# A change to a kernel

A Trainium2 kernel in raw Bass. Each change is traced through the code before it is run; then its result is given, and at the end why.

## The inputs

From the reference program:

~~~python
D_MODEL = 1024
BATCH = 1
SEQ = 256
DEPTH = 2
N_A_LAYERS = DEPTH // 2
N_B_LAYERS = DEPTH - N_A_LAYERS
RMS_EPS = 1e-6
RET_HEADS = D_MODEL // 256
RET_QK_DIM = D_MODEL // RET_HEADS
RET_V_DIM = 2 * D_MODEL // RET_HEADS
RET_IN_WIDTH = 6 * D_MODEL
RET_CHUNK = 128
RET_ROT_BASE = 10000.0
GN_EPS = 1e-6
ATT_HEADS = 16
ATT_HEAD_DIM = D_MODEL // ATT_HEADS
DIL_GROUPS = ((128, 1), (512, 4), (2048, 16))
N_GROUPS = 3
ATT_BLOCK = 128
ROPE_THETA = 500000.0
ROPE_DIMS = ATT_HEAD_DIM // 4
Q_WIDTH = N_GROUPS * ATT_HEADS * ATT_HEAD_DIM
D_FF = 2816
CONV_WIDTH = 3
CTX_LEN = 256
GRID_W = 64
FN_GROUPS = 4
FN_GROUP_DIM = 128
FN_WIDTH = FN_GROUPS * FN_GROUP_DIM
DA_HEADS = 4
DA_HEAD_DIM = 64
DA_V_DIM = 2 * DA_HEAD_DIM
DA_QK_WIDTH = DA_HEADS * 2 * DA_HEAD_DIM
DA_V_WIDTH = DA_HEADS * DA_V_DIM
DA_Q_BLOCK = 128
NA_HEADS = 8
NA_HEAD_DIM = 64
NA_WIDTH = NA_HEADS * NA_HEAD_DIM
NA_ROWS = 8
NA_COLS = 16
NA_Q_BLOCK_W = 16
NA_K_BLOCK_W = 32
ROPE_THETA_2 = 10000.0
def setup_inputs(seed=0):
    out = dict(first_inputs(seed))
    for name, value in second_inputs(seed + 1).items():
        if name != "x":
            out[name + "_2"] = value
    return out
def setup_inputs(seed=0):
    import zlib
    import numpy as np
    out = dict(_drawn_inputs(seed))
    spreads = {}
    factors = {'ret_gn_gain': 2.711,
     'kv_norm': 3.669,
     'norm_ffn_post': 3.246,
     'ffn_conv_b': 3.187,
     'b_ada_2': 3.881,
     'g_mix_2': 8.0,
     'g_ffn_2': 8.0,
     'b_gate_2': 8.0,
     'lam_2': 8.0,
     'subln_g_2': 23.468,
     'rpb_2': 8.0,
     'conv_b_2': 8.0,
     'g_final_2': 8.172}
    for name, (base, spread) in spreads.items():
        noise = np.random.default_rng([zlib.crc32(name.encode()), seed]).standard_normal(out[name].shape)
        drawn = base * np.exp(spread * noise) if base else spread * noise
        out[name] = __import__('jax').numpy.asarray(drawn.astype(out[name].dtype))
    for name, factor in factors.items():
        out[name] = (out[name] * factor).astype(out[name].dtype)
    return out
~~~

## The kernel

This version passes the check below. Parts that the changes do not touch are left out, as marked.

~~~python
import math
from contextlib import ExitStack
import numpy as np
import concourse.bass as bass
from concourse import mybir
F32 = mybir.dt.float32
F32R = mybir.dt.float32r
ALU = mybir.AluOpType
ACT = mybir.ActivationFunctionType
AX = mybir.AxisListType
P = 128
TOK = 256
NT = TOK // P
D = 1024
KD = D // P
BANK = 512
# ... lines 17 to 21 left out
DEPTH = 2
RET_HEADS, RET_DK, RET_DV = 4, 256, 512
GROUPS, ATT_HEADS, HD = 3, 16, 64
# ... lines 25 to 27 left out
NA_HEADS = 8
GRID_W, NA_ROWS, NA_COLS = 64, 8, 16
ROWS = TOK // GRID_W
RPB_H, RPB_R = (2 * NA_ROWS - 1) * (2 * NA_COLS - 1), 2 * NA_COLS - 1
# ... lines 32 to 40 left out
    base, at = {}, 0
# ... lines 42 to 46 left out
    at, where = 0, {}
# ... lines 48 to 62 left out
DFT_FEATURES = NT * TOK
TAB2_W = DFT_FEATURES + 3 * P + 2 * NT * HD + GRID_W
# ... lines 65 to 118 left out
    def __init__(self, name, sem, step=1):
        self.name, self.sem, self.step, self.count = name, sem, step, {}
        self.counted = False
    def begin(self, do):
        self.do, self.n, self.reached = do, 0, {}
        self.units = self.rounded = self.fills = 0
        self.tail = None
    def mark(self, *events):
        self.n += self.step
        if not self.counted:
            for event in events:
                self.count[event] = self.n
        return self.sem, self.step
# ... lines 132 to 134 left out
    def at(self, event):
        return self.sem, (self.count[event] if self.counted else self.count.get(event, 0))
    def last(self):
        return self.sem, self.n
    def wait_ge(self, sem, value):
        if self.reached.get(id(sem), 0) < value:
            self.reached[id(sem)] = value
            self.do.wait_ge(sem, value)
# ... lines 143 to 160 left out
class Joined:
    def __init__(self, first, n, rest):
        self.first, self.n, self.rest = first, n, rest
    def tile(self, k, t):
        return self.first.tile(k, t) if k < self.n else self.rest.tile(k - self.n, t)
class Kernel:
# ... lines 167 to 169 left out
    def __init__(self, nc, ctx, dram):
        self.nc, self.dram = nc, dram
# ... lines 172 to 175 left out
        def two_views(name, width, here=(F32R, "r"), over=(F32, "f")):
            at = -(-nc.sbuf_base // 32) * 32
            first = sb(f"{name}_{here[1]}", width, here[0])
# ... lines 179 to 185 left out
        sb("aT", 2 * KD * TOK)
        self.row = sb("gain_row", D)[:, :]
        self.tab_r, self.tab = two_views("tables", max(TAB1_W, TAB2_W))
# ... lines 189 to 193 left out
        self.aT, self.aT_x = [Split(self.aT_two[:, 0, :, s, :], self.aT_two[:, 1, :, s, :]) for s in range(2)]
# ... lines 195 to 204 left out
        self.mod = sb("mod_cols", DEPTH * 48 * 2)[:, :].rearrange("p (l m s) -> p l m s", l=DEPTH, s=2)
        self.stat = sb("stats", 128)
        self.psum = ctx.enter_context(nc.psum_tensor("acc", [P, N_BANKS, BANK], F32))
        self.pe, self.act, self.dve, self.pool = [Front(n, sem(f"{n}_done")) for n in ("pe", "act", "dve", "pool")]
        self.sp = Front("sp", sem("sp_done"))
        self.w_hi, self.w_lo = sem("weight_hi_rounded"), sem("weight_lo_rounded")
        self.unit_in = [sem(f"unit_in_{i}") for i in range(self.SLOTS)]
        self.dma = {n: Front(n, sem(f"in_{n}"), 16) for n in ("x0", "x1", "hc", "cols", "tab", "tab2", "row", "rpb", "bias0",
                                                             "bias1", "lam", "kept", "out")}
        self.place, self.smalls, self.small_at = {}, {}, self.WARMS
        self.order, self.roundings = [], [0]
    def begin(self):
        self.free_banks, self.tenant, self.kept = list(range(N_BANKS)), {}, ()
    def at_r(self, offset, width):
        return self.arena_r[:, offset:offset + width]
    def at(self, offset, width):
        return self.arena[:, offset:offset + width]
# ... lines 222 to 227 left out
    def small(self, key, n=1):
        if key not in self.smalls:
# ... lines 230 to 247 left out
    def ps(self, key):
        b, n = self.place[key]
        if n == 1:
            return self.psum[:, b, :]
        return self.psum[:, b:b + 2, :].rearrange("p b n -> p (b n)")
def pe_bank(K, pe, key, n=1, bank=None):
# ... lines 254 to 262 left out
    K.place[key] = (bank, n)
    for b in range(bank, bank + n):
        before = ("free", K.tenant.get(b))
        if before in K.act.count:
            pe.wait_ge(*K.act.at(before))
        if before in K.dve.count:
            pe.wait_ge(*K.dve.at(before))
        K.tenant[b] = key
# ... lines 271 to 274 left out
def keep_banks(K, *banks):
    K.free_banks += list(K.kept)
    for b in banks:
        K.free_banks.remove(b)
    K.kept = banks
def sp_weights(K, sp):
    for i, unit in enumerate(K.order):
        if i >= K.SLOTS:
            sp.wait_ge(*K.pe.at(("unit", i - K.SLOTS)))
        sp.do.dma_start(K.ring_raw[:, K.slot(i)], K.dram["weights"][unit]).then_inc(K.unit_in[i % K.SLOTS], 16)
# ... lines 285 to 301 left out
def act_unit(K, act, n=1, ahead=None):
# ... lines 303 to 306 left out
def dve_unit(K, dve, n=1, ahead=None):
# ... lines 308 to 323 left out
    pe.do.matmul(out, a.hi, b.hi, start=start, stop=False)
    pe.do.matmul(out, a.hi, b.lo, start=False, stop=False)
# ... lines 326 to 328 left out
def pe_project(K, pe, s, x, n_k, chunks, ready, behind=None, early=False, between=None, banks=(None, None)):
    for c, units in enumerate(chunks):
        keys = [(s, c, t) for t in range(NT)]
        out = [pe_bank(K, pe, key, 1, bank) for key, bank in zip(keys, banks)]
        for u, unit in enumerate(units):
            i, w = pe_unit(K, pe, unit)
            k_here = min(4, n_k - 4 * u)
            for k in range(k_here):
                kk = 4 * u + k
                pe.wait_ge(*ready(kk))
                for t in range(NT):
                    events = []
                    if kk == n_k - 1:
                        events.append(("full", keys[t]))
                    if k == k_here - 1 and t == NT - 1:
                        events.append(("unit", i))
                    pe_products(pe, out[t], x.tile(kk, t), w[:, k * BANK:(k + 1) * BANK], kk == 0, kk == n_k - 1, events)
                if between and k % 2:
                    between(2 * u + k // 2)
            if early and u == 0 and behind:
                behind(c)
        if behind and not early:
            behind(c)
        for key in keys:
            give_bank(K, key)
def pe_wide(K, pe, s, x, n_k, base, ready, behind=None, first=None, between=None):
# ... lines 355 to 357 left out
    for span in spans:
# ... lines 359 to 362 left out
        for at, (n, k, t) in enumerate(steps):
            i, w = held[n]
            kk = 2 * span[n] + k
            if between and len(span) > 1 and 2 * at == len(steps):
                between()
            pe.wait_ge(*ready(kk))
# ... lines 369 to 382 left out
def pe_turn(K, pe, s, n_k, tile, ready, by_class=False):
    for n, k0 in enumerate(range(0, n_k, 2)):
        key = (s, "T", n)
        ps = pe_bank(K, pe, key)
# ... lines 387 to 401 left out
def act_turn(K, act, s, n_k, out, free=(), scale=None, shift=None, first=0):
# ... lines 403 to 405 left out
        key, hi = (s, "T", n), pair(out.hi, k0)
        act.wait_ge(*K.pe.at(("full", key)))
        ps = K.ps(key)
# ... lines 409 to 427 left out
def dve_turn(K, dve, s, n_k, out, free=(), scale=None, shift=None, first=0):
    for x in free:
        dve.wait_ge(*x)
    for n, k0 in list(enumerate(range(0, n_k, 2)))[first:]:
        key, hi, lo = (s, "T", n), pair(out.hi, k0), pair(out.lo, k0)
        ps = K.ps(key) if key in K.place else None
        if shift is not None:
            full = K.at(norm_at(s) + 2048 + (n % 2) * 2 * TOK, 2 * TOK)
            if n % 2:
# ... lines 437 to 440 left out
                dve.do.tensor_scalar(full[:, HALVES[0]], ps[:, HALVES[0]], scale(k0), shift(k0), ALU.mult,
                                     ALU.add).then_inc(*dve.mark())
                dve.do.tensor_scalar(full[:, HALVES[1]], ps[:, HALVES[1]], scale(k0 + 1), shift(k0 + 1), ALU.mult,
                                     ALU.add).then_inc(*dve.mark((s, "full", n), ("free", key)))
# ... lines 445 to 456 left out
EPSILONS = (D * EPS, EPS, P * SUBLN_EPS)
def dve_root(K, dve, key, n=1):
# ... lines 459 to 462 left out
def act_root(K, act, key, total, eps, ready):
# ... lines 464 to 466 left out
    act.do.activation(K.small((key, "root"), n), total, ACT.Sqrt,
                      bias=K.eps[:, EPSILONS.index(eps):EPSILONS.index(eps) + 1]).then_inc(*act.mark((key, "root")))
# ... lines 469 to 474 left out
def normed(K, s=None):
    return K.at(norm_at(s), NT * D).rearrange("p (t d) -> p t d", t=NT)
def dve_norm(K, dve, s, src, ready, free):
# ... lines 478 to 481 left out
    dve.do.tensor_tensor_reduce(out=xn[:, 0, :], in0=src[:, 0, :], in1=src[:, 0, :], scale=1.0, scalar=0.0, op0=ALU.mult,
                                op1=ALU.add, accum_out=K.small((s, "total", 0))).then_inc(*dve.mark((s, "square", 0)))
# ... lines 484 to 498 left out
def pe_norm_turn(K, pe, s, n_s=None):
    xn = normed(K, s)
    pe_turn(K, pe, n_s or s, KD, lambda t, k: xn[:, t, k * P:(k + 1) * P], lambda t: [K.dve.at((s, "xn", t))], s == "n_dil")
def lo_ready(K, s):
    return lambda k: K.dve.at((s, "lo", k // 2))
def everyone(K, event):
    return [K.pe.at(event), K.act.at(event), K.dve.at(event), K.pool.at(event)]
def pool_row(K, pool, s, src):
    pool.wait_for_all(K, (s, "start"))
    pool.do.dma_start(K.row, src.unsqueeze(0).to_broadcast([P, D])).then_inc(*K.dma["row"].mark((s, "row")))
ADA_GROUPS = 3
def act_cond(K, act):
    act.wait_ge(*K.dma["cols"].at("cols"))
    act.do.activation(K.cond, K.col("cond", 0, 16), ACT.Silu).then_inc(*act.mark("cond"))
def pe_fill(K, pe, count=1):
# ... lines 514 to 516 left out
        key = ("ada", group)
        ps = K.ps(key) if k else pe_bank(K, pe, key)
# ... lines 519 to 528 left out
def act_fill(K, act, count=1, ahead=None):
    act_unit(K, act, count, ahead)
    act.fills += count
def dve_fill(K, dve, count=1, ahead=None):
    for _ in range(count):
# ... lines 534 to 536 left out
        if k == KD - 1:
# ... lines 538 to 540 left out
            if ("kept", group - 1) in K.dma["kept"].count:
                dve.wait_ge(*K.dma["kept"].at(("kept", group - 1)))
# ... lines 543 to 550 left out
    key = ("ada_T", group)
    ps = pe_bank(K, pe, key)
# ... lines 553 to 558 left out
def dve_tail(K, dve):
# ... lines 560 to 563 left out
    key = ("ada_T", group)
    d = K.mod[:, l, 16 * g:16 * g + 16, :]
    dve.wait_ge(*K.pe.at(("full", key)))
    bias = K.col("b_ada", 48 * l + 16 * g, 16).rearrange("p (c j) -> p j c", j=4).unsqueeze(3).to_broadcast([P, 4, 4, 2])
    dve.do.tensor_tensor(d.rearrange("p (c j) s -> p j c s", j=4), K.ps(key)[:, 0:32].rearrange("p (j c s) -> p j c s", c=4, s=2),
                         bias, ALU.add).then_inc(*dve.mark(("free", key), ("mod", l, 2 * g), ("mod", l, 2 * g + 1)))
    if g != 1:
# ... lines 571 to 574 left out
        dve.do.scalar_tensor_tensor(d, d, 1.0, gain, ALU.add, ALU.mult).then_inc(*dve.mark(("mod", l, part)))
# ... lines 576 to 585 left out
def act_add_normed(K, act, s, t, scratch, free):
# ... lines 587 to 590 left out
        key = (s, "w", t, c)
# ... lines 592 to 595 left out
    act.do.activation(K.small((s, "total", t)), sums[:, 0:1], ACT.Identity, bias=sums[:, 1:2]).then_inc(*act.mark((s, "total", t)))
    act_root(K, act, (s, "post", t), K.small((s, "total", t)), D * EPS, act.last())
def dve_add_normed(K, dve, s, t, scratch):
# ... lines 599 to 601 left out
    dve.wait_ge(*K.dma["row"].at((s, "row")))
    for c in range(2):
        key, y = (s, "w", t, c), scratch[:, D + c * BANK:D + (c + 1) * BANK]
# ... lines 605 to 608 left out
        dve.do.scalar_tensor_tensor(xo, y, math.sqrt(D), xo, ALU.mult, ALU.add).then_inc(*dve.mark((s, "x", t)))
def act_own_norm(K, act, s, n, src, t, free):
# ... lines 611 to 618 left out
    act.do.activation(K.small(((n, t), "root")), total, ACT.Sqrt, scale=1 / D,
                      bias=K.small((n, "rest", t))).then_inc(*act.mark(((n, t), "root")))
def dve_own_norm(K, dve, s, n, src, t, free, gain=None):
# ... lines 622 to 626 left out
    dve.do.tensor_tensor_reduce(out=xn[:, t, right], in0=src[:, t, right], in1=src[:, t, right], scale=1 / D, scalar=EPS,
                                op0=ALU.mult, op1=ALU.add, accum_out=K.small((n, "rest", t))).then_inc(*dve.mark(((n, t), "rest")))
# ... lines 629 to 648 left out
    for key in keys:
# ... lines 650 to 654 left out
def pe_close_own(K, pe, s, n, x, n_k, base, ready, behind=None):
    pe_wide(K, pe, s, x, n_k, base, ready, behind)
    for t in range(NT):
        for key in wide_keys(s, t):
# ... lines 659 to 665 left out
        for key in wide_keys(s, t):
# ... lines 667 to 670 left out
def act_wide_units(K, act, s, n_k, behind=None, first=None, ahead=None):
# ... lines 672 to 679 left out
def dve_wide_units(K, dve, s, n_k, behind=None, first=None, ahead=None):
# ... lines 681 to 689 left out
def act_follow_own(K, act, s, n, src, scale, shift=None, columns=()):
# ... lines 691 to 693 left out
def dve_follow_own(K, dve, s, n, src, scale, shift=None, columns=()):
# ... lines 695 to 706 left out
def pe_ffn_up(K, pe, s, base, ready, behind):
    for j in range(FF_PAIRS):
        keys = [(s, "up", j, side) for side in range(2)]
        out = [pe_bank(K, pe, key) for key in keys]
        for u in range(2):
            i, w = pe_unit(K, pe, base + 2 * j + u)
            for k in range(4):
                kk = 4 * u + k
# ... lines 715 to 723 left out
        for key in keys:
            give_bank(K, key)
        behind(j)
def act_ffn_up(K, act, s, n_conv, tap, bias, weight, function, behind):
    act.wait_for_all(K, (s, "start"))
    for j in range(FF_PAIRS):
# ... lines 730 to 735 left out
        for f in range(2 * n_conv):
            key = (s, "up", j, f // 2)
            act.wait_ge(*K.pe.at(("full", key)))
            act.do.activation(cb[:, f * TOK:(f + 1) * TOK], K.ps(key)[:, (f % 2) * TOK:(f % 2 + 1) * TOK], ACT.Identity,
                              bias=bias(ff_tile(f, j)), scale=weight(tap, ff_tile(f, j))).then_inc(*act.mark((s, "tap", j, f // 2)))
# ... lines 741 to 780 left out
        key = (s, "up", j, 1)
# ... lines 782 to 809 left out
def pe_close_other(K, pe, s, n, x, n_k, base, ready, first=None):
# ... lines 811 to 813 left out
    def between():
# ... lines 815 to 818 left out
        for key in wide_keys(s, t):
# ... lines 820 to 822 left out
def act_ffn1(K, act, l, n, follow):
    s = f"ffn1_{l}"
    act.here((s, "start"))
    bias, weight = conv1(K, l)
# ... lines 827 to 872 left out
def act_close_other(K, act, s, n, n_k, follow, add, first=None):
# ... lines 874 to 884 left out
def dve_close_other(K, dve, s, n, n_k, follow, add, first=None):
# ... lines 886 to 918 left out
    ps = pe_bank(K, pe, key)
# ... lines 920 to 924 left out
def act_flip_chunk(K, act, key, dst, event, scale=1.0):
# ... lines 926 to 940 left out
        key = (s, "scores", h)
        ps = pe_bank(K, pe, key)
# ... lines 943 to 1048 left out
        key = (s, "scores", h)
# ... lines 1050 to 1055 left out
        key = (s, "values", h, t)
# ... lines 1057 to 1100 left out
GEMM_BANKS, O_BANKS = (4, 5), (6, 7)
# ... lines 1102 to 1116 left out
    at = DIL_WIDTH * (2 * (n % 2) + x)
    return (K.hc_flat, K.tab, K.row)[n // 2][:, at:at + DIL_WIDTH]
def dil_mask(K, t):
    at = DIL_MASK + DIL_WIDTH * t
# ... lines 1121 to 1152 left out
        ps = [pe_bank(K, pe, key) for key in keys]
        pe.wait_ge(*K.act.at((s, "k", 5, 1)))
        for g, (at, width) in enumerate(zip(DIL_AT, DIL_WIDTHS)):
# ... lines 1156 to 1162 left out
        for key in keys:
# ... lines 1164 to 1175 left out
        key = (s, "o", p // 2)
        ps = pe_bank(K, pe, key) if i % 4 == 0 else K.ps(key)
# ... lines 1178 to 1273 left out
def dve_dilated(K, dve, a, n, follow):
    s = "dil"
    dve.here((s, "start"))
    def rotate(name, c):
        for t in range(NT):
# ... lines 1279 to 1293 left out
            dve.do.tensor_tensor(o[:, :, hf:2 * hf], ta[:, :, hf:2 * hf], tb[:, :, 0:hf],
                                 ALU.add).then_inc(*dve.mark((s, name, "rot", c, t)))
# ... lines 1296 to 1347 left out
def pool_dilated(K, pool):
# ... lines 1349 to 1352 left out
    pool.do.dma_start(K.row, K.dram["norm_mix_post"][1].unsqueeze(0).to_broadcast([P, D])).then_inc(*K.dma["row"].mark((s, "row")))
# ... lines 1354 to 1358 left out
BIAS = 17408
ACC = 14336
GATE_BIAS = 2048
RPB_SPAN = (ROWS - 1) * RPB_R + GRID_W
# ... lines 1363 to 1374 left out
class Attention:
# ... lines 1376 to 1378 left out
        self.diff = kind == "diff"
        self.first, self.heads = (1, DA_HEADS) if self.diff else (4, NA_HEADS)
# ... lines 1381 to 1399 left out
    def near_e(self, K, i, x=None):
# ... lines 1401 to 1403 left out
    def bias(self, K, p, x):
        return K.at(NEAR_BIAS + 1024 * (p % 2) + 512 * x, 512)
    def raw_bias(self, K, h):
        at = TAB2_W + h * RPB_SPAN
# ... lines 1408 to 1416 left out
def in_unit(l, c):
    base, _ = unit_base()
    return [base[f"in_{l}"] + 2 * c, base[f"in_{l}"] + 2 * c + 1]
def pe_fourier(K, pe, s):
    u = tokens(K, BIAS)
    pe.wait_ge(*K.dma["tab2"].at("tab2"))
    pe.wait_ge(*K.act.at((s, "u", 1)))
    for g in range(4):
        key = (s, "dft", g)
        ps = pe_bank(K, pe, key)
# ... lines 1427 to 1440 left out
        key = (s, "dft2", g)
        ps = pe_bank(K, pe, key)
# ... lines 1443 to 1451 left out
def pe_diff_step(K, pe, A, i):
    s, n_kt, last = A.s, A.width // P, len(A.items)
    def scores(n):
        t, h = A.items[n]
        keys = [(s, "scores", n, m) for m in range(2)]
        ps = [pe_bank(K, pe, key) for key in keys]
        pe.wait_ge(*K.act.at((s, "q", 1)))
        for j, (kk, _) in enumerate(A.keys):
            for m in range(2):
                rows = slice(HD * m, HD * (m + 1))
                ins = pe.do.matmul(ps[m][:, j * TOK:(j + 1) * TOK], A.q[rows, h, t * P:(t + 1) * P], kk[rows, h, :],
                                   start=j == 0, stop=j == len(A.keys) - 1)
                if j == len(A.keys) - 1:
                    ins.then_inc(*pe.mark(("full", keys[m])))
        for key in keys:
            give_bank(K, key)
    def turn(n):
        key = (s, "turn", n)
        ps = pe_bank(K, pe, key)
        pe.wait_ge(*K.dve.at((s, "weights", n)))
        for j in range(n_kt):
            ins = pe.do.transpose(ps[:, j * P:(j + 1) * P], A.e(K, n, 0)[:, j * P:(j + 1) * P], K.ident)
        ins.then_inc(*pe.mark(("full", key)))
        give_bank(K, key)
    def values(n):
        t, h = A.items[n]
        key = (s, "o", t)
        ps = pe_bank(K, pe, key, 1, O_BANKS[t]) if h == 0 else K.ps(key)
        pe.wait_ge(*K.act.at((s, "pT", n)))
        pe.wait_ge(*K.act.at((s, "v", 1)))
        for j in range(n_kt):
            vv = A.keys[j // NT][1][:, j % NT, h * P:(h + 1) * P]
            ins = pe.do.matmul(ps[:, h * P:(h + 1) * P], A.pT(K, n)[:, j * P:(j + 1) * P], vv, start=j == 0, stop=j == n_kt - 1)
        ins.then_inc(*pe.mark(("full", key), (s, "values", n)))
    if i < last:
        scores(i)
    if 0 <= i - 2 < last:
        turn(i - 2)
    if 0 <= i - 3 < last:
        values(i - 3)
# ... lines 1492 to 1502 left out
        n, key = i - 2, (s, "turn", i - 2)
# ... lines 1504 to 1507 left out
def dve_diff_step(K, dve, A, i):
    s, last = A.s, len(A.items)
    def combine(n):
# ... lines 1511 to 1516 left out
        dve.do.scalar_tensor_tensor(e0, e0, r[:, 0:1], e1, ALU.mult, ALU.add).then_inc(*dve.mark((s, "weights", n)))
# ... lines 1518 to 1523 left out
    def output(n):
# ... lines 1525 to 1527 left out
        key, o, sq = (s, "o", t), A.out(K, t), K.at(DA_SQUARES + 512 * t, BANK)
# ... lines 1529 to 1533 left out
        dve.do.tensor_reduce(K.sums[:, t * DA_HEADS:(t + 1) * DA_HEADS], sq.rearrange("p (h d) -> p h d", d=P), AX.X,
                             ALU.add).then_inc(*dve.mark((s, "sums", t)))
# ... lines 1536 to 1556 left out
        key = (s, "turn", n)
        ps = pe_bank(K, pe, key, 2 * w // BANK)
# ... lines 1559 to 1567 left out
        key = (s, "o", p // 2)
        ps = pe_bank(K, pe, key, 1, O_BANKS[p // 2]) if (t, p % 2) == (0, 0) else K.ps(key)
# ... lines 1570 to 1581 left out
        key = (s, "scores", n)
        ps = pe_bank(K, pe, key, 2)
        pe.wait_ge(*K.act.at((s, "q", 1)))
        for j, (kk, _) in enumerate(A.keys):
# ... lines 1586 to 1602 left out
        key = (s, "turn", i - 2)
# ... lines 1604 to 1611 left out
        key, low = (s, "scores", i), K.small((s, "low", i), 2)
# ... lines 1613 to 1621 left out
def dve_near_step(K, dve, A, i):
# ... lines 1623 to 1638 left out
    if i < last:
        p, t = A.items[i]
        key, low = (s, "scores", i), K.small((s, "low", i), 2)
        dve.wait_ge(*K.pe.at(("full", key)))
        for x in range(2):
            ps = K.ps(key)[:, BANK * x:BANK * x + w]
            if A.biased:
                if i >= 4:
                    dve.wait_ge(*K.pe.at((s, "values", i - 4)))
                dve.wait_ge(*K.pool.at((s, "bias", i)))
# ... lines 1649 to 1653 left out
def pool_near(K, pool, A):
# ... lines 1655 to 1658 left out
    pool.wait_ge(*K.dma["tab2"].at("tab2"))
    for n, (p, t) in enumerate(A.items):
        if n % 4 == 0:
            pool.wait_ge(*K.dma["rpb"].at((s, "raw", t)))
# ... lines 1663 to 1668 left out
        for x in range(2):
            if n < 2:
                pool.do.memset(A.bias(K, p, x)[:, TOK:2 * TOK], 0.0).then_inc(*pool.mark())
            dst = A.bias(K, p, x)
# ... lines 1673 to 1675 left out
            pool.do.tensor_tensor(turned, mask, rows, ALU.subtract).then_inc(*pool.mark((s, "bias", n)))
# ... lines 1677 to 1679 left out
def pool_raw_bias(K, pool, A, t):
    dst = K.tab[:, TAB2_W:TAB2_W + NA_HEADS * RPB_SPAN].rearrange("p (h s) -> p h s", s=RPB_SPAN)
    for rr in range(P // GRID_W):
        qr = t * (P // GRID_W) + rr
        src = bass.AP(tensor=K.dram["rpb"].tensor,
                      offset=A.l * NA_HEADS * RPB_H + RPB_H - 1 - (NA_ROWS - 1 - qr) * RPB_R - (NA_COLS - 1) - (RPB_SPAN - 1),
                      ap=[[1, GRID_W], [RPB_H, NA_HEADS], [1, RPB_SPAN]])
# ... lines 1687 to 1694 stand in the diff
                          (K.dve if A.rope else K.act).at((A.s, name, "in", t)))
    return flips
def act_heads(K, act, A, name, only_kv, before):
    if A.rope:
        return
    for t in range(NT):
        key = heads_key(A, name, t)
# ... lines 1702 to 1704 left out
        act.do.activation(A.head_in(K, t, only_kv)[0], K.ps(key), ACT.Copy).then_inc(
            *act.mark(("free", key), (A.s, name, "in", t)))
def dve_heads(K, dve, A, name, before):
    if not A.rope:
        return
    for t in range(NT):
        key = heads_key(A, name, t)
        out, ta, tb = A.head_in(K, t, False)
        cs = [K.tab[:, o + t * HD:o + (t + 1) * HD].unsqueeze(1).to_broadcast([P, 8, HD]) for o in (COS2, SIN2)]
# ... lines 1714 to 1716 left out
        dve.wait_ge(*K.dma["tab2"].at("tab2"))
# ... lines 1718 to 1724 left out
        dve.do.tensor_tensor(half(out, 1), half(ta, 1), half(tb, 0), ALU.add).then_inc(*dve.mark((A.s, name, "in", t)))
def act_heads_turned(K, act, A, name, dst, scale=1.0):
# ... lines 1727 to 1738 left out
def pool_keep_rows(K, pool, l, part):
    group = ADA_GROUPS * l + part // 2
    pool.wait_ge(*K.dve.at(("rows", group)))
    for n in range(2):
        at = 32 * (2 * (part % 2) + n)
        pool.do.dma_start(K.dram["gate_rows"][l, part // 3, :, n * BANK:(n + 1) * BANK],
                          K.cond_rows[at:at + 2, :]).then_inc(*K.dma["kept"].mark(("kept", group)))
def pool_gate_row(K, pool, l, part, ctx):
    s = gate_of(l, part, ctx)
    bias = K.at(GATE_BIAS, D)
    pool.here((s, "begin"))
    pool.wait_for_all(K, (s, "begin"))
    pool.do.dma_start(bias, K.dram["b_ada"][l, part * D:(part + 1) * D].unsqueeze(0).to_broadcast([P, D])).then_inc(
        *K.dma["row"].mark())
    pool.wait_ge(*K.dma["kept"].at(("kept", ADA_GROUPS * l + part // 2)))
    pool.do.dma_start(K.row, gate_rows(K, l, part, ctx).unsqueeze(0).to_broadcast([P, D])).then_inc(
        *K.dma["row"].mark((s, "loaded")))
    pool.wait_ge(*K.dma["row"].at((s, "loaded")))
    pool.do.tensor_tensor(K.row, K.row, bias, ALU.add).then_inc(*pool.mark((s, "row")))
def dve_add_gated(K, dve, s, row, res, t, free, scratch=None):
    for x in free:
        dve.wait_ge(*x)
    dve.wait_ge(*K.pool.at((row, "row")))
    for c in range(2):
        key, y = (s, "w", t, c), K.at((BIAS if scratch is None else scratch) + c * BANK, BANK)
        xo = res[:, t, c * BANK:(c + 1) * BANK]
        dve.wait_ge(*K.pe.at(("full", key)))
        dve.do.tensor_tensor(y, K.ps(key), K.row[:, c * BANK:(c + 1) * BANK], ALU.mult).then_inc(*dve.mark(("free", key)))
        dve.wait_ge(*dve.last())
        dve.do.tensor_tensor(xo, xo, y, ALU.add).then_inc(*dve.mark((s, "x", t), (s, "x", t, c)))
# ... lines 1769 to 1775 stand in the diff
    pe.here((s, "start"))
    ready = lo_ready(K, a)
    todo = [lambda: pe_tail(K, pe)]
    if only_kv:
        pe_modulation(K, pe, 1, 0)
        pe_modulation(K, pe, 1, 1)
    else:
        pe_project(K, pe, (s, "u"), K.aT, KD, [in_unit(l, 0)], ready, lambda c: pe_tail(K, pe))
    diff, near = kinds(K, s, ctx, l)
    if only_kv:
        for A in (diff, near):
            k_flips = pe_heads(K, pe, A, "k", a, A.first + 1, only_kv, lambda c: pe_tail(K, pe))
            pe_project(K, pe, (A.s, "v"), K.aT, KD, [in_unit(l, A.first + 2)], ready, lambda c, k_flips=k_flips: k_flips(), early=True)
    if only_kv:
# ... lines 1790 to 1792 left out
    def behind_k(c):
        pe_tail(K, pe)
        pe_fourier(K, pe, s)
    k_flips = pe_heads(K, pe, diff, "k", a, diff.first + 1, only_kv, behind_k)
    def behind_q(c):
        pe_fourier_features(K, pe, s)
# ... lines 1799 to 1815 stand in the diff
        pe_near_step(K, pe, near, i)
    def near_end(c):
        for i in range(NEAR_STEPS - 2, NEAR_STEPS):
            pe_near_step(K, pe, near, i)
        pe.here((s, "merge"))
    keep_banks(K, *GEMM_BANKS, *O_BANKS)
    pe_project(K, pe, (s, "g", 0, 0), K.aT, KD, [in_unit(l, 7)], ready, near_end, True, None, GEMM_BANKS)
    keep_banks(K)
    def turn_out():
        pe_turn(K, pe, (diff.s, "out"), 4, lambda t, k: diff.out(K, t)[:, k * P:(k + 1) * P], lambda t: [K.dve.at((diff.s, "out", t))])
    row = gate_of(l, 2, ctx)
# ... lines 1827 to 1830 left out
    step = 0
    for j in range(2):
        for br in range(3):
# ... lines 1834 to 1867 left out
def act_mix(K, act, l, ctx, n, follow):
    s, only_kv = mix_tag(l, ctx), ctx and l == DEPTH - 1
# ... lines 1870 to 1878 left out
    diff, near = kinds(K, s, ctx, l)
    if only_kv:
        for A in (diff, near):
# ... lines 1882 to 1931 left out
    row = gate_of(l, 2, ctx)
# ... lines 1933 to 1935 left out
    step = 0
    for j in range(2):
        for br in range(3):
# ... lines 1939 to 1966 left out
def dve_mix(K, dve, l, ctx, n, follow):
    s, only_kv = mix_tag(l, ctx), ctx and l == DEPTH - 1
# ... lines 1969 to 1978 left out
    diff, near = kinds(K, s, ctx, l)
    if only_kv:
        for A in (diff, near):
# ... lines 1982 to 2004 left out
    for i in range(NEAR_STEPS):
        if i >= NEAR_STEPS - 2:
            dve_unit(K, dve, 1)
        dve_near_step(K, dve, near, i)
    dve.here((s, "merge"))
    dve_diff_scale(K, dve, diff)
    def turn_out():
        dve_turn(K, dve, (diff.s, "out"), 4, branch(K, 1), [dve.at(("lambda", l))], lambda k: K.keep_cols[:, 8 * l + 6:8 * l + 7])
    row = gate_of(l, 2, ctx)
# ... lines 2014 to 2017 left out
    step = 0
    for j in range(2):
        for br in range(3):
            i = step % 2
            if step:
                dve_unit(K, dve, 2)
            dve_tail(K, dve)
            if step == 0:
                dve_modulation(K, dve, l, 2)
            if step == 4:
                turn_acc(0)
            dve.wait_ge(*K.dma[f"bias{i}"].at((s, "b_gate", step)))
            for t in range(NT):
                key, g = ((s, "g", j, br), 0, t), K.at(1024 * i + 512 * t, 512)
                dve.wait_ge(*K.pe.at(("full", key)))
                if step == 0:
# ... lines 2034 to 2040 stand in the diff
                turn_out()
                dve.here((row, "begin"))
            for t in range(NT):
                key, g = ((s, "b", j, br), 0, t), K.at(1024 * i + 512 * t, 512)
                dst = acc[:, t, j * BANK:(j + 1) * BANK]
                dve.wait_ge(*K.pe.at(("full", key)))
                dve.wait_ge(*K.act.at((s, "gate", step, t)))
                if br == 0:
# ... lines 2049 to 2053 left out
                dve.do.tensor_tensor(dst, dst, g, ALU.add).then_inc(*dve.mark((s, "acc", t, j), (s, "acc_step", step)))
# ... lines 2055 to 2059 left out
    add = lambda t: dve_add_gated(K, dve, s, row, res, t, everyone(K, (s, "merged")) if t == 0 else [dve.at((s, "x", 0))])
    if (l, ctx) == (DEPTH - 1, 0):
        dve_wide_units(K, dve, s, KD, None, lambda: turn_acc(1), 2)
        for t in range(NT):
            add(t)
            dve_own_norm(K, dve, s, n, K.x, t, everyone(K, (s, "low")))
# ... lines 2066 to 2071 stand in the diff
    if not only_kv:
# ... lines 2073 to 2078 stand in the diff
        step = 0
        for j in range(2):
# ... lines 2081 to 2089 stand in the diff
    for event in ("end", "merged", "begin", "low"):
        pool.here((s, event))
def ffn2_tag(l, ctx):
    return f"ffn2_{l}_{'ctx' if ctx else 'lat'}"
def conv2(K, l):
    return (lambda tile: K.col("conv2_b", 44 * l + tile)), (lambda k, tile: K.col("conv2_w", (3 * l + k) * 44 + tile))
def up2_fill(l, j):
    return l == 0 and 1 <= j <= 8
def pe_ffn2(K, pe, l, ctx, a, n):
    base, _ = unit_base()
    s, row = ffn2_tag(l, ctx), gate_of(l, 5, ctx)
    pe.here((s, "start"))
    def behind(j):
        pe_tail(K, pe)
        if j == 0:
            pe_modulation(K, pe, l, 5)
            pe.here((row, "begin"))
        if up2_fill(l, j):
            pe_fill(K, pe)
    pe_ffn_up(K, pe, s, base[f"up2_{l}"], lo_ready(K, a), behind)
# ... lines 2110 to 2113 left out
def act_ffn2(K, act, l, ctx, n, follow):
    s, row = ffn2_tag(l, ctx), gate_of(l, 5, ctx)
    act.here((s, "start"))
    bias, weight = conv2(K, l)
# ... lines 2118 to 2128 left out
def dve_ffn2(K, dve, l, ctx, n, follow):
    s, row = ffn2_tag(l, ctx), gate_of(l, 5, ctx)
# ... lines 2131 to 2143 left out
    def add(t):
# ... lines 2145 to 2148 left out
JOINT = "ffn2_0"
JOINT_TAGS = ("ffn2_0_ctx", "ffn2_0_lat")
JOINT_H, JOINT_TMP, JOINT_Y = 4096, 15360, 3072
JOINT_PARTS = [(0, 2), (1, 3)]
def joint_aT(K):
    return [K.aT, K.aT_x]
# ... lines 2155 to 2162 left out
        self.K, self.stream = K, stream
    def place(self, u):
        at = JOINT_TMP + 1024 * ((FF_PAIRS * self.stream + u + 1) % 3)
        return Split(self.K.at_r(at, BANK), self.K.at_r(at + BANK, BANK))
    def tile(self, k, t):
        return self.place(k // 2)[:, k % 2 * TOK + t * P:k % 2 * TOK + (t + 1) * P]
def joint_ready(K, stream):
    return lambda k: K.dve.at((JOINT, "lo", stream, k // 2))
def pe_joint_first(K, pe, held, stream, ready, between):
    keys = [(JOINT, "first", stream, side) for side in range(2)]
# ... lines 2173 to 2179 stand in the diff
            events = []
            if kk == KD - 1 and f % 2:
                events.append(("full", keys[f // 2]))
            if stream and k == 3 and f == 3:
                events.append(("unit", i))
            pe_products(pe, out[f // 2][:, (f % 2) * TOK:(f % 2 + 1) * TOK], w[:, k * BANK + f * P:k * BANK + (f + 1) * P],
                        joint_aT(K)[stream][:, kk, :], kk == 0 and f % 2 == 0, kk == KD - 1 and f % 2 == 1, events)
    for key in keys:
        give_bank(K, key)
def pe_joint(K, pe, a, b, n):
# ... lines 2190 to 2197 left out
    pe_joint_first(K, pe, held, 0, lo_ready(K, a), lambda: pe_norm_turn(K, pe, b))
    behind(0)
    pe_joint_first(K, pe, held, 1, lo_ready(K, b), lambda: None)
    for j in range(1, FF_PAIRS):
        keys = {f: (s, "up", j, f) for part in JOINT_PARTS for f in part}
        out = {}
        for u in range(2):
            i, w = pe_unit(K, pe, base["up2_0"] + 2 * j + u)
            for k in range(4):
                kk = 4 * u + k
# ... lines 2208 to 2217 left out
        for key in keys.values():
# ... lines 2219 to 2228 left out
def act_joint_first(K, act, stream):
    bias, weight = conv2(K, 0)
    cb = joint_tmp(K, stream)
    for f in range(4):
        key = (JOINT, "first", stream, f // 2)
        act.wait_ge(*K.pe.at(("full", key)))
        act.do.activation(cb[:, f * TOK:(f + 1) * TOK], K.ps(key)[:, (f % 2) * TOK:(f % 2 + 1) * TOK], ACT.Identity,
                          bias=bias(ff_tile(f, 0)), scale=weight(1, ff_tile(f, 0))).then_inc(*act.mark((JOINT, "tap", stream, f // 2)))
# ... lines 2237 to 2239 left out
def act_joint_taps(K, act, j, x):
    bias, weight = conv2(K, 0)
# ... lines 2242 to 2246 left out
        key = (JOINT, "up", j, f)
# ... lines 2248 to 2303 left out
def dve_joint_taps(K, dve, ps, buf, tile, key, m, side):
    _, weight = conv2(K, 0)
    for i, (k, sh) in enumerate(CENTRED_TAPS[1:]):
# ... lines 2307 to 2310 left out
        dve.do.scalar_tensor_tensor(d, x[:, :, max(0, sh):TOK - max(0, -sh)], weight(k, tile), d, ALU.mult,
                                    ALU.add).then_inc(*dve.mark(("free", key), (JOINT, "conv", m, side)))
# ... lines 2313 to 2315 left out
        key, cols = (JOINT, "first", stream, f // 2), slice((f % 2) * TOK, (f % 2 + 1) * TOK)
# ... lines 2317 to 2325 left out
        key = (JOINT, "up", j, f)
# ... lines 2327 to 2354 left out
def dve_joint(K, dve, b, inside, n, follow):
# ... lines 2356 to 2390 left out
    add = lambda t: dve_add_gated(K, dve, tag, gate_of(0, 5, 0), K.x, t, [dve.last()], JOINT_Y)
# ... lines 2392 to 2408 left out
def dve_output(K, dve, s, t):
    dve.wait_ge(*K.dma["row"].at("g_final"))
# ... lines 2411 to 2419 left out
LAMBDAS = 3072
# ... lines 2421 to 2427 left out
def dve_lambdas(K, dve):
    lam = K.at(LAMBDAS, 512)
    dve.wait_ge(*K.dma["lam"].at("lam"))
    for l in range(DEPTH):
        k = K.keep_cols[:, 8 * l:8 * l + 8]
        for i in range(2):
# ... lines 2434 to 2436 left out
            dve.do.tensor_reduce(k[:, i:i + 1], a, AX.X, ALU.add).then_inc(*dve.mark(("lambda_sums", l)))
# ... lines 2438 to 2440 left out
        dve.do.tensor_scalar(k[:, 5:6], k[:, 4:5], -lambda_init(l), None, ALU.add).then_inc(*dve.mark())
# ... lines 2442 to 2445 left out
    at = lambda s: (lambda K: x_ready(K, s))
# ... lines 2447 to 2452 left out
def sp_program(K, sp, out):
    sp.do.dma_start(K.x[:, 0, :], K.dram["x"][0, 0:P, :]).then_inc(*K.dma["x0"].mark("x0"))
    sp_weights(K, sp)
    for t in range(NT):
        for c in range(2):
            cols = slice(c * BANK, (c + 1) * BANK)
            sp.wait_ge(*K.dve.at(("y", "xn", t, c)))
            sp.do.dma_start(out[0, t * P:(t + 1) * P, cols], normed(K)[:, t, cols]).then_inc(*K.dma["out"].mark(("out", t)))
    sp.wait_ge(*K.dma["out"].at(("out", NT - 1)))
# ... lines 2462 to 2476 left out
def act_program(K, act):
    f = follows(K)
    act.warms = 0
    act.do.dma_start(K.x[:, 1, :], K.dram["x"][0, P:2 * P, :]).then_inc(*K.dma["x1"].mark("x1"))
    act.do.dma_start(K.cols[:, :], K.dram["cols"]).then_inc(*K.dma["cols"].mark("cols"))
# ... lines 2482 to 2485 left out
    act.wait_ge(*K.dma["cols"].at("cols"))
# ... lines 2487 to 2500 left out
def dve_program(K, dve):
# ... lines 2502 to 2504 left out
    dve.wait_ge(*K.dma["cols"].at("cols"))
# ... lines 2506 to 2518 left out
def pool_program(K, pool):
    pool.do.memset(K.ident_plain, 0.0).then_inc(*pool.mark())
    pool.wait_ge(*pool.last())
    pool.do.affine_select(out=K.ident_plain, in_=K.ident_plain, compare_op=ALU.not_equal, fill=1.0, base=0, pattern=[[-1, P]],
                          channel_multiplier=1).then_inc(*pool.mark("ident"))
# ... lines 2524 to 2527 left out
    pool.do.dma_start(K.tab[:, 0:TAB1_W], K.dram["tab1"]).then_inc(*K.dma["tab"].mark("tab"))
# ... lines 2529 to 2533 left out
    pool.do.dma_start(K.tab[:, 0:TAB2_W], K.dram["tab2"]).then_inc(*K.dma["tab2"].mark("tab2"))
    pool.do.dma_start(K.hc, K.dram["ctx"].rearrange("b (t p) d -> p (b t) d", p=P)).then_inc(*K.dma["hc"].mark("hc"))
# ... lines 2536 to 2538 left out
    pool.do.dma_start(K.at(LAMBDAS, 512), K.dram["lam"].rearrange("l a d -> (l a d)").unsqueeze(0).to_broadcast([P, 512])).then_inc(
# ... lines 2540 to 2546 left out
    pool.do.dma_start(K.hc_flat[:, 0:D], K.dram["g_final"].unsqueeze(0).to_broadcast([P, D])).then_inc(*K.dma["row"].mark("g_final"))
# ... lines 2548 to 2604 left out
def kernel(**inputs):
# ... lines 2606 to 2637 left out
    dram = {k[3:]: nc.dram_tensor(k, v.shape, F32, kind="ExternalInput").ap() for k, v in arrays.items()}
    dram["gate_rows"] = nc.dram_tensor("gate_rows", (DEPTH, 2, 2, D), F32, kind="Internal").ap()
# ... lines 2640 to 2643 left out
~~~

## The check

Each version is built for the chip and then run in the instruction-level simulator with its race detector on. The run must end, and the outputs must be finite and agree with the reference within bounds. A version can fail by a data race, a semaphore race, a deadlock, NaN or inf, wrong values, a read of memory that it has not written, or a refusal by the build. The simulator fills memory that was never written with NaN and refuses most reads of bytes that still belong to an earlier tile. The race detector takes semaphore waits and drains, with what follows from them, as order. Queue order serves between TensorE's matmuls and transposes, except in the row-tile case below; on another engine it does not order a compute instruction's write after an earlier compute instruction's read, whatever the distance. It also counts as data races, when nothing orders them, two engines on one PSUM bank and 32-partition quadrant, reads included; two matmuls from different row tiles of one tiling mode into one bank and quadrant; and two Pool instructions in which different Q7 cores both read or both write the same 16 partitions, the cores being counted from each operand's start partition. A wait on an engine's compute instruction covers its earlier compute instructions. Most reads of SBUF or PSUM bytes last written under another tensor's name are refused, padding included.

## Change 1, to the kernel above

~~~diff
--- before.py
+++ after.py
@@ -1687,8 +1687,8 @@
         pool.do.dma_start(dst[rr * GRID_W:(rr + 1) * GRID_W, :, :], src).then_inc(*K.dma["rpb"].mark((A.s, "raw", t)))
 def heads_key(A, name, t):
     return ((A.s, name), 0, t)
-def pe_heads(K, pe, A, name, a, c, only_kv, behind, between=None, early=False):
-    pe_project(K, pe, (A.s, name), K.aT, KD, [in_unit(A.l, c)], lo_ready(K, a), behind, early, between)
+def pe_heads(K, pe, A, name, a, c, only_kv, behind, between=None, early=False, banks=(None, None)):
+    pe_project(K, pe, (A.s, name), K.aT, KD, [in_unit(A.l, c)], lo_ready(K, a), behind, early, between, banks)
     def flips():
         for t in range(NT):
             pe_flip_chunk(K, pe, (A.s, name, "T", t), A.head_in(K, t, only_kv)[0],
@@ -1769,7 +1769,7 @@
 def kinds(K, tag, ctx, l):
     return [Attention(K, tag, kind, ctx, l) for kind in ("diff", "near")]
 def merge_fills(l, step):
-    return l * (1, 1, 1, 1, 2, 2)[step]
+    return l * (1, 2, 2, 2, 1, 0)[step]
 def pe_mix(K, pe, l, ctx, a, n):
     base, _ = unit_base()
     s, only_kv = mix_tag(l, ctx), ctx and l == DEPTH - 1
@@ -1799,17 +1799,17 @@
         k_flips()
     q_flips = pe_heads(K, pe, diff, "q", a, diff.first, only_kv, behind_q)
     pe_project(K, pe, (diff.s, "v"), K.aT, KD, [in_unit(l, diff.first + 2)], ready, lambda c: q_flips(), early=True)
-    keep_banks(K, *O_BANKS)
+    keep_banks(K, *GEMM_BANKS, *O_BANKS)
     near_k = pe_heads(K, pe, near, "k", a, near.first + 1, only_kv, lambda c: pe_tail(K, pe),
-                      lambda n: pe_diff_step(K, pe, diff, n))
-    near_q = pe_heads(K, pe, near, "q", a, near.first, only_kv, lambda c: near_k(), lambda n: pe_diff_step(K, pe, diff, 4 + n), True)
+                      lambda n: pe_diff_step(K, pe, diff, n), False, GEMM_BANKS)
+    near_q = pe_heads(K, pe, near, "q", a, near.first, only_kv, lambda c: near_k(), lambda n: pe_diff_step(K, pe, diff, 4 + n), True,
+                      GEMM_BANKS)
     def between_v(n):
         if n < 3:
             pe_diff_step(K, pe, diff, 8 + n)
         if n == 2:
             pe_near_step(K, pe, near, 0)
             pe_near_step(K, pe, near, 1)
-    keep_banks(K, *GEMM_BANKS, *O_BANKS)
     pe_project(K, pe, (near.s, "v"), K.aT, KD, [in_unit(l, near.first + 2)], ready, lambda c: near_q(), True, between_v, GEMM_BANKS)
     keep_banks(K, *O_BANKS)
     for i in range(2, NEAR_STEPS - 2):
@@ -2034,7 +2034,7 @@
                     dve.wait_for_all(K, (s, "merge"))
                 if step >= 2:
                     dve.wait_ge(*dve.at((s, "acc_step", step - 2)))
-                dve.do.tensor_tensor(g, K.ps(key), K.at(BIAS + 512 * i, 512), ALU.add).then_inc(
+                dve.do.tensor_tensor(g, K.ps(key), gate_bias(K, step), ALU.add).then_inc(
                     *dve.mark(("free", key), (s, "g", step, t)))
             dve_unit(K, dve, 1)
             if step == 0:
@@ -2066,6 +2066,13 @@
         dve_turn(K, dve, n, KD, K.aT, turn_free(K, s) + follow.columns(K), follow.scale(K), follow.shift(K))
     else:
         dve_close_other(K, dve, s, n, KD, follow, add, lambda: turn_acc(1))
+def gate_bias(K, step):
+    at = TAB2_W + NA_HEADS * RPB_SPAN
+    return K.at(BIAS + BANK * (step % 2), BANK) if step else K.tab[:, at:at + BANK]
+def pool_gate_bias(K, pool, l, s, step):
+    n = BANK * (2 * (step % 3) + step // 3)
+    pool.do.dma_start(gate_bias(K, step), K.dram["b_gate"][l][n:n + BANK].unsqueeze(0).to_broadcast([P, BANK])).then_inc(
+        *K.dma[f"bias{step % 2}"].mark((s, "b_gate", step)))
 def pool_mix(K, pool, l, ctx):
     s, only_kv = mix_tag(l, ctx), ctx and l == DEPTH - 1
     pool.here((s, "start"))
@@ -2073,6 +2080,7 @@
         _, near = kinds(K, s, ctx, l)
         if near.biased:
             pool_raw_bias(K, pool, near, 0)
+        pool_gate_bias(K, pool, l, s, 0)
         pool_near(K, pool, near)
         pool.here((s, "merge"))
         pool.wait_for_all(K, (s, "merge"))
@@ -2081,9 +2089,8 @@
             for br in range(3):
                 if step >= 2:
                     pool.wait_ge(*K.act.at((s, "gate", step - 2, NT - 1)))
-                row = K.dram["b_gate"][l][(2 * br + j) * BANK:(2 * br + j + 1) * BANK]
-                pool.do.dma_start(K.at(BIAS + 512 * (step % 2), 512), row.unsqueeze(0).to_broadcast([P, BANK])).then_inc(
-                    *K.dma[f"bias{step % 2}"].mark((s, "b_gate", step)))
+                if step:
+                    pool_gate_bias(K, pool, l, s, step)
                 if step == 1:
                     pool_gate_row(K, pool, l, 2, ctx)
                 step += 1
@@ -2173,7 +2180,7 @@
     out = [pe_bank(K, pe, key) for key in keys]
     for kk in range(KD):
         (i, w), k = held[kk // 4], kk % 4
-        if kk == 6:
+        if kk == 7:
             between()
         pe.wait_ge(*ready(kk))
         for f in range(4):
~~~

### Trace

1. The diff, hunk by hunk.
   - `pe_heads` gains `banks`, passed on to `pe_project`.
   - `merge_fills` goes from (1,1,1,1,2,2) to (1,2,2,2,1,0), times l.
   - `pe_mix`: `keep_banks(K, *GEMM_BANKS, *O_BANKS)` moves ahead of near k and near q, which now write banks 4 and 5.
   - DVE gate add: the bias operand becomes `gate_bias(K, step)`.
   - New `gate_bias`: step 0 lives in `K.tab` at `TAB2_W + NA_HEADS * RPB_SPAN`, 512 columns. The other steps stay at BIAS + 512 * (step % 2). New `pool_gate_bias` issues the DMA on semaphore in_bias0 or in_bias1.
   - `pool_mix`: the step 0 DMA moves before `pool_near` and before the "merge" wait. Steps 1 to 5 stay in the loop.
   - `pe_joint_first`: `between()` moves from kk 6 to kk 7.

2. Fills. The old sum is 8 and the new sum is 8, which equals KD, so one ada group still completes, now at step 4 instead of 5. Step 5 has count 0; for l = 0 every step already has count 0, so a zero count is a form the helpers meet already. The callers are left out, but they share one function, so the unit order moves alike. This closes.

3. Bank removal. `keep_banks` first returns the kept banks, then does `free_banks.remove(b)`, which needs 4, 5, 6 and 7 free. At the new place `pe_project` for diff v has just given back its two keys. The Fourier and flip helpers are partly left out; the old line already removed 6 and 7 here. Later `keep_banks(K, *O_BANKS)` returns 4 and 5. Nothing printed holds them, so this part closes.

4. Is there a cycle through banks 4 and 5? near k takes 4 and 5, then near q calls `pe_bank` on the same two and waits for `("free", ((near,"k"),0,t))` before its first matmul. That event comes from `act_heads` or `dve_heads` after near k is full, and PE has issued diff steps 0 to 3 by then. A cycle needs ACT or DVE to run diff step 4 before draining near k. The order in `act_mix` and `dve_mix` is left out, so it stays open without evidence. The diff steps rotate over banks 0 to 3: scores take two and a turn takes one, as they already did during near v.

5. Operand at step 0. RPB_SPAN = 3 * 31 + 64 = 157, and 8 * 157 = 1256. TAB2_W = 512 + 384 + 256 + 64 = 1216. The start is column 2472 and the end is 2984. Raw bias rows occupy 1216 to 2471, and tab2 occupies 0 to 1215, so there is no overlap. The view is as wide as max(TAB1_W, TAB2_W); TAB1_W is left out. A fp32 SBUF operand in the DVE add beside a PSUM input is legal, since only one tensor input comes from PSUM.

6. Who owns columns 2472 to 2983 before the DMA? Earlier these are tab1. Pool's earlier waits before the tab2 load are left out, and the raw bias load relies on the same release. The BIAS area itself is still used by Fourier input (`u = tokens(K, BIAS)`), which explains why step 0 was moved elsewhere. Within the tab view, the name written (`K.tab`) is the name read.

7. Reuse of that place by the next mix. The reader is the DVE add at step 0. In the loop, Pool at step 2 waits `K.act.at((s, "gate", 0, 1))`, and the gate at step 0 consumes g from DVE, after both adds. So the next mix's overwrite comes after the old reads. The data hazard closes.

8. The semaphore needs a separate run, because the step 0 DMA of a mix shares in_bias0 with steps 2 and 4. In one mix the values are base+16, base+32 and base+48. The step 2 issue is after gate 0, and the step 4 issue is after gate 2, so each earlier wait on in_bias0 is done. The last trips: at step 5 Pool waits for `("gate", 3, 1)` only, then issues on in_bias1. Nothing after it waits for bias step 4 or gate step 4.

9. Is the next mix's step 0 DMA ordered after the DVE wait for base+48? The tail of `pool_mix` consists of `pool.here` marks for "end", "merged", "begin" and "low". The next `pool_mix` starts with `pool.here((s, "start"))`, possibly `pool_raw_bias`, whose printed body only starts DMAs, and then `pool_gate_bias(..., 0)`. Before the change the order came from `pool.wait_for_all(K, (s, "merge"))` of the new mix, which implied that DVE had passed all six old steps. The new DMA is ahead of that wait, and ahead of `pool_near`'s waits too.

10. Are two full mixes adjacent on Pool? The joint FFN for layer 0 treats `ffn2_0_ctx` and `ffn2_0_lat` together, so both layer 0 mixes run before it, with no FFN gate row between them. Their row work sits inside step 1. Lines of `pool_program` that could add a wait are left out; the fills suggest none, since layer 0 merges fill nothing. The ("kept", 1) rows were needed by the first mix already.

11. Consequence. Pool can run on after issuing bias 4 and 5 of the first mix. With the DMA for step 4 in flight, the second mix's step 0 DMA also increments in_bias0. DVE waits for base+48. The Trainium skill's DMA page warns that each transfer posts increments from up to 16 engines that finish independently, and that two DMAs in flight on one semaphore let a wait pass before the first has landed. Queue order on Pool does not help. The wait for base+48 can therefore be met by increments of either transfer.

12. `pe_joint_first` at kk 7: `ready(7)` is `("lo", 3)`, already awaited at kk 6. `between()` runs the norm turn of the second stream for stream 0 only, one k later. It needs DVE's xn of b, which does not depend on that last k. Banks are taken in the same order. This closes.

13. Weighing. The open bank order of step 4 and the width of step 5 rest on unseen lines. The shared in_bias0 between adjacent layer 0 mixes follows from printed code, unless a wait hidden in `pool_program` separates them. The forecast is a semaphore race on in_bias0, at the DVE wait for bias step 4 of the first layer 0 mix.

Verdict before the run: it fails with a semaphore race (chance of passing: 30 in 100).

### Result

The version failed with a semaphore race.

~~~text
SemaphoreRace: DVE (I-15510) waits for semaphore $120 in_bias0 >= 48, which can be met by Pool (I-19770) (incremented it to 48) and also by Pool (I-19775) (incremented it to 64): on hardware the wait may pass after either.
~~~

## Trying a fix

Steps 9 and 11 found this. Pool I-19770, which brings in_bias0 to 48, is step 4's DMA; Pool I-19775, bringing it to 64, is the next mix's step 0 DMA. Pool must wait for 48 before leaving `pool_mix`, which keeps the early load.

~~~diff
--- before.py
+++ after.py
@@ -2095,4 +2095,5 @@
                     pool_gate_row(K, pool, l, 2, ctx)
                 step += 1
+        pool.wait_ge(*K.dma["bias0"].at((s, "b_gate", 4)))
     for event in ("end", "merged", "begin", "low"):
         pool.here((s, event))
~~~

The increment to 64 now follows Pool's wait for 48, so it is ordered after every increment that the DVE wait counts, which is enough. Pool waits only for a DMA it has already issued, so no cycle arises. In_bias1 needs nothing, since step 1 stays behind the next "merge" wait. The remaining risk is a hidden second fault, most likely over the earlier users of tab columns 2472 to 2983. Chance of passing: 80 in 100.

The patched version passed the check.

The pass confirms that Pool's wait for step 4's load orders the two increments for the race detector; the patched version was not run on a chip. It cures the fault rather than quieting the check. The load stays ahead of "merge", but its overlap with step 4's DMA is given up, and the wait also runs where no full mix follows. It could instead stand just before the next step 0 load. The try's "must" is too strict: a Pool wait for DVE's `(s, "g", 4, 0)` mark, which comes after the DVE wait for 48, would also order the pair.

## Why change 1 failed

The rule behind the message, for DMA increments of 16 on one semaphore: those that a wait does not count must be ordered after that wait or after the ones it counted. The Trainium skill's DMA page agrees, since two DMAs in flight on one semaphore can fill each other's count. Before the change, `pool.wait_for_all(K, (s, "merge"))` stood ahead of step 0's DMA. A chip could run step 4's add on a buffer in which part of step 4's bias had not landed and step 2's still stood.

The trace in hindsight. The forecast was right. Step 9 decided it, by finding that step 0's DMA had moved ahead of the "merge" wait; step 8 supplied the count and step 11 the mixed increments. Step 10 rested on left-out lines of `pool_program` ("the fills suggest none"); the message shows that no wait there orders the pair, and that the two mixes are those of layer 0 is likely, since the ids name no mix. Steps 4, 5 and 6 left open the order on banks 4 and 5, the width of the table view and its earlier users; the patched version keeps these parts of the change and passes, which settles them for the build and the simulator, not for a chip.

To carry over. When a DMA is moved ahead of a wait on other engines, check whether that wait also kept its semaphore's increments behind the previous round's last wait, or behind the increments which that last wait counts, even where the new destination buffer is free. One of the two orders is enough.
